# A change to a kernel

A Trainium2 kernel in Tile. Each change is traced through the code before it is run; then its result is given, and at the end why.

## The inputs

From the reference program:

~~~python
D_MODEL = 1024
BATCH = 1
SEQ = 2048
DEPTH = 1
N_MIXERS = 3
NORM_EPS = 1e-6
RW_HEAD = 64
RW_HEADS = D_MODEL // RW_HEAD
RW_WIDTH = RW_HEADS * RW_HEAD
RW_DECAY_RANK = 64
RW_AAA_RANK = 64
RW_VRES_RANK = 32
RW_GN_EPS = 64e-5
SSD_EXPAND = 2
SSD_WIDTH = SSD_EXPAND * D_MODEL
SSD_HEAD = 64
SSD_HEADS = SSD_WIDTH // SSD_HEAD
SSD_GROUPS = 8
SSD_STATE = 128
SSD_CONV = 4
SSD_CHUNK = 128
SSD_CONV_DIM = SSD_WIDTH + 2 * SSD_GROUPS * SSD_STATE
SB_HEAD = 64
SB_HEADS = D_MODEL // SB_HEAD
SB_WIDTH = SB_HEADS * SB_HEAD
SB_BLOCK = 128
SB_SCALE = 1.0 / math.sqrt(SB_HEAD)
kernel_name = "hybrid_rwkv7_ssd_stickbreak_trunk"
_drawn_inputs = setup_inputs
def setup_inputs(seed: int = 0) -> dict:
    key = jax.random.key(seed)
    kx, k0, k1, k2, k3 = jax.random.split(key, 5)
    inputs = {"x": jax.random.normal(kx, (BATCH, SEQ, D_MODEL), jnp.float32)}
    inputs.update(_rwkv_params(k0, "l0_", value_residual=False))
    inputs.update(_mamba2_params(k1, "l1_"))
    inputs.update(_stickbreak_params(k2, "l2_"))
    inputs.update(_rwkv_params(k3, "l3_", value_residual=True))
    return inputs
def setup_inputs(seed=0):
    import zlib
    import numpy as np
    out = dict(_drawn_inputs(seed))
    spreads = {}
    factors = {'l0_w_up': 5.356, 'l0_k_k': 2.77, 'l0_gn_w': 2.712, 'l0_gn_b': 8.0}
    for name, (base, spread) in spreads.items():
        noise = np.random.default_rng([zlib.crc32(name.encode()), seed]).standard_normal(out[name].shape)
        drawn = base * np.exp(spread * noise) if base else spread * noise
        out[name] = __import__('jax').numpy.asarray(drawn.astype(out[name].dtype))
    for name, factor in factors.items():
        out[name] = (out[name] * factor).astype(out[name].dtype)
    return out
~~~

## The kernel

This version passes the check below. Parts that the changes do not touch are left out, as marked.

~~~python
import math
from collections import deque
from contextlib import ExitStack
import concourse.bass as bass
import concourse.tile as tile
from concourse import mybir
F32 = mybir.dt.float32
F32R = mybir.dt.float32r
I32 = mybir.dt.int32
BF16 = mybir.dt.bfloat16
AF = mybir.ActivationFunctionType
ALU = mybir.AluOpType
AX = mybir.AxisListType
PSUM = bass.MemoryType.PSUM
DRAM = bass.MemoryType.DRAM
P = 128
D = 1024
NCT = D // P
HEADS = 16
N = 64
NP = 8
L = 32
TB = 256
NC = TB // L
NORM_EPS = 1e-6
F, BG, EV, EV0, GWE, BNE, LOW, SLOW, FAST, INV, INVC = (2, 4), 1.6, (0, 0, 0), (0, 0, 0), 0, 0, 36, 0.7, 1.3, (8, 10), 0.5
LIM = 1.0
INL = (0, 0, 3, 3, 3, 0, 0, 0)
INA, INB = (0, 0, 0, 4, 3, 3, 3, 1), (0, 0, 4, 2, 2, 2, 0, 1)
PEE = mybir.EngineType.PE
MANUAL = {PEE, mybir.EngineType.DVE, mybir.EngineType.Activation, mybir.EngineType.Pool}
GN_EPS = 64e-5
PARAMS = ("norm", "mu_r", "mu_w", "mu_k", "mu_v", "mu_a", "mu_g", "w0", "a0", "k_k", "k_a", "r_k")
PI = {n: i for i, n in enumerate(PARAMS)}
def rwkv7_kernel(ctx, tc, a, T):
    nc = tc.nc
    NB = T // TB
    NT = T // P
    NCH = T // L
    mul, add, sub = ALU.mult, ALU.add, ALU.subtract
    def stt(out, in0, s, in1, op0, op1):
        return nc.vector.scalar_tensor_tensor(out=out, in0=in0, scalar=s, in1=in1, op0=op0, op1=op1)
    def tt(out, in0, in1, op):
        return nc.vector.tensor_tensor(out=out, in0=in0, in1=in1, op=op)
    def ts(out, in0, s1, s2, op0, op1=None):
        if op1 is None:
            nc.vector.tensor_scalar(out=out, in0=in0, scalar1=s1, scalar2=None, op0=op0)
        else:
            nc.vector.tensor_scalar(out=out, in0=in0, scalar1=s1, scalar2=s2, op0=op0, op1=op1)
    def act(out, in_, f, **k):
        nc.scalar.activation(out, in_, f, **k)
    cpool = ctx.enter_context(tc.tile_pool(name="cpool", bufs=1))
    dram = ctx.enter_context(tc.tile_pool(name="dram", bufs=1, space=DRAM))
    consts = cpool.tile([P, 192], F32, name="consts")
    nc.sync.dma_start(consts, a["consts"])
    ident = consts[:, 0:128]
    mask = consts[:, 128:192]
    prm = cpool.tile([P, len(PARAMS), NCT], F32, name="prm")
    nc.sync.dma_start(prm, a["params"])
    def pr(n, i):
        return prm[:, PI[n], i : i + 1]
    dprm = cpool.tile([P, 4, NCT], F32, name="dprm")
# ... lines 63 to 66 left out
    rstd = cpool.tile([P, NT], F32, name="rstd")
    v_d = dram.tile([T, D], F32, name="v_d")
    vc_d = dram.tile([T, D], F32, name="vc_d")
    g_d = dram.tile([T, D], F32, name="g_d")
    lo_d = [dram.tile([P, TB], F32, name=f"lo_d{b}") for b in range(NB)]
    up_d = dram.tile([NP, P, 2, P], F32, name="up_d")
    mkr_d = [dram.tile([P, 2, NCT, TB], F32, name=f"mkr_d{b}") for b in range(NB)]
    bn_d = [dram.tile([2, P, HEADS], F32, name=f"bn_d{b}") for b in range(NB)]
    wo_d = lambda p: mkr_d[2 + p // 4].rearrange("p k c t -> p (k c t)")[:, p % 4 * D : p % 4 * D + D]
    pl_d = [dram.tile([P, NC, NP], F32, name=f"pl_d{b}") for b in range(NB)]
    sm_d = [dram.tile([P, 2, NC, NP, 64], F32, name=f"sm_d{b}") for b in range(NB)]
    bt_d = [dram.tile([P, NC // 2, 2, NP, 64], F32, name=f"bt_d{b}") for b in range(NB)]
    def split(hi, lo, x, eng=None):
        nc.scalar.copy(hi, x)
        (eng or nc.vector).tensor_tensor(out=lo, in0=x, in1=hi.bitcast(F32), op=sub)
    def rsqrt(pool, out, x, shape, nm):
        y = pool.tile(shape, F32, name=nm + "y", tag="rq", bufs=3)
        t = pool.tile(shape, F32, name=nm + "t", tag="rq", bufs=3)
        h = pool.tile(shape, F32, name=nm + "h", tag="rq", bufs=3)
        ts(y.bitcast(I32), x.bitcast(I32), -0.5, 1597463007.0, mul, add)
        ts(h, x, -0.5, None, mul)
        for it in range(3):
            tt(t, y, y, mul)
            tt(t, t, h, mul)
            stt(y if it < 2 else out, t, 1.5, y, add, mul)
    mixp = ctx.enter_context(tc.tile_pool(name="mixp", bufs=1))
    wpool = ctx.enter_context(tc.tile_pool(name="wpool", bufs=4 * NCT))
    def wtile(nm, shape, dt=F32R):
        return wpool.tile(shape, dt, name=nm, tag="w")
    def stager(pool, n, bufs, tag="stage"):
        def f(nm):
            return pool.tile([P, n], F32, name=nm, tag=tag, bufs=bufs)
        f.n, f.ahead = n, bufs
        return f
    def load_w(src, nm, stage, eng=lambda i: None):
        hi, lo, st = [], [], []
        k = D // stage.n
        def load(i):
            st.append(stage(f"{nm}s{i}"))
            nc.sync.dma_start(st[i], src[i // k * P : (i // k + 1) * P, i % k * stage.n : (i % k + 1) * stage.n])
        def ahead(n):
            while len(st) < min(n, k * NCT):
                load(len(st))
        def step(i):
            ct, q = divmod(i, k)
            if q == 0:
                hi.append(wtile(f"{nm}h{ct}", [P, D]))
                lo.append(wtile(f"{nm}l{ct}", [P, D]))
            ahead(i + stage.ahead)
            sl = slice(q * stage.n, (q + 1) * stage.n)
            split(hi[ct][:, sl], lo[ct][:, sl], st[i], eng(i))
# ... lines 118 to 121 left out
        hi, lo, st = [], [], []
        n = 512 // P
        def ahead(n_):
            while len(st) < min(n_, NP * NCT // n):
                p, q = divmod(len(st), NCT // n)
                st.append(stage(f"{nm}s{len(st)}").rearrange("p (c n) -> p c n", n=P))
                nc.sync.dma_start(st[-1], src[n * P * q : n * P * (q + 1), p * P : (p + 1) * P].rearrange("(c p) n -> p c n", p=P))
        def step(i):
            p, q = divmod(i, NCT // n)
            if q == 0:
                hi.append(wtile(f"{nm}h{p}", [P, NCT, P]))
                lo.append(wtile(f"{nm}l{p}", [P, NCT, P]))
            ahead(i + stage.ahead)
            sl = slice(q * n, (q + 1) * n)
            split(hi[p][:, sl], lo[p][:, sl], st[i])
        ahead(stage.ahead)
        return ((lambda c, p: hi[p][:, c]), (lambda c, p: lo[p][:, c])), [lambda i=i: step(i) for i in range(NP * NCT // n)]
    def do(steps, lo=0, hi=1):
        for x in steps[int(lo * len(steps)) : int(hi * len(steps))]:
            x()
    def load_mix(k, mix, b, pool=False, n=NCT // 2):
        hi, lo = mix
        for x in range(0, NCT, n):
            nc.sync.dma_start(lo[:, x : x + n].bitcast(F32), mkr_d[b][:, k, x : x + n])
        def step(x):
            raw = lo[:, x].bitcast(F32)
            nc.scalar.copy(hi[:, x], raw)
            (nc.gpsimd if pool and x % 2 else nc.vector).tensor_tensor(out=lo[:, x], in0=raw, in1=hi[:, x].bitcast(F32), op=sub)
        return [lambda x=x: step(x) for x in range(NCT)]
    def passes(lh, ll, rh, rl):
        for ct in range(NCT):
            for k, (x, y) in enumerate(((lh, rh), (lh, rl), (ll, rh))):
                yield x(ct), y(ct), ct == 0 and k == 0, ct == NCT - 1 and k == 2
    def gate(rows, ns, ps, pool, nm):
        go = pool.tile([P, 512], F32, name=f"go{nm}", tag="vo", bufs=3)
        act(go, ps, AF.Tanh, scale=0.5)
        stt(go, go, 1.0, ps, add, mul)
        nc.sync.dma_start(g_d[rows, ns], go)
    def urgent():
        return tc.high_priority(offset=100000)
# ... lines 162 to 164 left out
    half = lambda h: slice(64 * h, 64 * h + 64)
    stat, dk, xs = [], [], []
    def load_c(ch):
        g, c = divmod(ch, NC)
        nc.sync.dma_start(stat[ch % len(stat)], sm_d[g][:, :, c])
        for h in range(2):
            nc.sync.dma_start(dk[ch % len(dk)][half(h), h], bt_d[g][half(c % 2), c // 2, h])
    def load_v(ch):
        x = xs[ch % len(xs)]
        for h in range(2):
            nc.gpsimd.memset(x[bu(h), h], 0.0)
            nc.sync.dma_start(x[kv(h), h],
                              vc_d[ch * L : (ch + 1) * L, 512 * h : 512 * h + 512].rearrange("t (p n) -> t p n", n=N))
    pls, bns, ys, misc, bank, evs, more = {}, {}, {}, [], [None] * 4, list(EV0), [None]
    first = [0]
    live = lambda w: misc[0][:, 256 * w : 256 * w + 256].rearrange("p (q n) -> p q n", q=4)
    def new_y(t):
        ys[t] = more[0](t)
    def load_g(g):
        o = 512 + 64 * (g % 2)
        pls[g] = misc[0][:, o : o + 64].rearrange("p (c e) -> p c e", e=NP)
        o = 640 + 32 * (g % 3)
        bns[g] = misc[0][:, o : o + 32].rearrange("p (c e) -> p c e", e=NP)
        for h in range(2):
            nc.sync.dma_start(pls[g][half(1 - h)], pl_d[g][half(h)])
            nc.sync.dma_start(bns[g][half(h)], bn_d[g].rearrange("q (c t) h -> t (q c) h", t=64)[:, :, NP * h : NP * h + NP])
    def decay(ch):
        g, c = divmod(ch, NC)
        for h in range(2):
            H = half(1 - h)
            nc.gpsimd.tensor_tensor(out=dk[ch % len(dk)][H, h], in0=ident[H, None, H].broadcast_to([64, NP, N]),
                                    in1=pls[g][H, c, :, None].broadcast_to([64, NP, N]), op=mul)
    def ev(i, h):
        return nc.vector.tensor_copy if h < evs[i] else nc.scalar.copy
    def r_state(ch, w):
        st, x, y = stat[ch % len(stat)], xs[ch % len(xs)], bank[w][:, ch % 2]
        for p in range(4):
            for h in range(2):
                nc.tensor.matmul(y[half(h), p], st[:, h, 4 * w + p], x[:, h, 4 * w + p], start=(p == 0), stop=(p == 3),
                                 tile_position=(0, 64 * h))
        gs = live(w)
        with urgent():
            for h in range(2):
                nc.scalar.copy(gs[bu(h)], y[kv(h)])
    def r_u(ch, w):
        st, x, gs = stat[ch % len(stat)], xs[ch % len(xs)], live(w)
        for p in range(4):
            for h in range(2):
                rb = bu(h)
                nc.tensor.matmul(bank[2][rb, p], st[rb, h, 4 * w + p, ca], gs[rb, p], start=True, stop=True,
                                 tile_position=(rb.start, rb.start))
        with urgent():
            for h in range(2):
                ev(0, h)(x[bu(h), h, 4 * w : 4 * w + 4], bank[2][bu(h)])
    def r_d(ch, w):
        if ch + 1 == NCH:
            return
        d, x = dk[ch % len(dk)], xs[ch % len(xs)]
        dp = bank[3]
        for p in range(4):
            for h in range(2):
                nc.tensor.matmul(dp[half(1 - h), p], d[:, h, 4 * w + p], x[:, h, 4 * w + p], start=True, stop=True,
                                 tile_position=(0, 64 * (1 - h)))
        with urgent():
            for h in range(2):
                ev(1, h)(xs[(ch + 1) % len(xs)][half(1 - h), h, 4 * w : 4 * w + 4], dp[half(1 - h)])
    def r_y(ch, w):
        st, x, c = stat[ch % len(stat)], xs[ch % len(xs)], ch % 4
        for p in range(4):
            for h in range(2):
                rb = bu(h)
                nc.tensor.matmul(bank[w][rb, ch % 2, p], st[rb, h, 4 * w + p, cr], x[rb, h, 4 * w + p], start=False,
                                 stop=(p == 3), skip_group_check=True, tile_position=(rb.start, rb.start))
        t = ch // 4
        if c == 0 and w == 0:
            new_y(t)
        with urgent():
            for h in range(2):
                o = 64 * h + L * (c % 2)
                ev(2, h)(ys[t][o : o + L, c // 2, 4 * w : 4 * w + 4], bank[w][bu(h), ch % 2])
    def chunk(ch, state, fill):
        g, c = divmod(ch, NC)
        if c == 2 and g + 1 < NB:
            load_g(g + 1)
        r_state(ch, 0)
# ... lines 250 to 256 left out
            load_v(ch + 2)
        if ch + 3 < NCH:
            load_c(ch + 3)
            decay(ch + 3)
        r_u(ch, 0)
        fill(1)
        r_state(ch, 1)
# ... lines 264 to 268 left out
        fill(3)
    dense, evacs, turned, served, al = deque(), deque(), set(), [0.0, 0.0], {}
    eng = lambda i: nc.gpsimd if i else nc.vector
    def fill(n):
        served[0] = min(served[0], 6) + n * (FAST if len(dense) > 2 * LOW else 1 if len(dense) > LOW else SLOW)
        while served[0] > 0 and dense:
            dense.popleft()[0]()
            served[0] -= 1
    def drain(key):
        while any(x[1] == key for x in dense):
            dense.popleft()[0]()
    def tail(t):
# ... lines 281 to 285 left out
        st, out = {}, []
        part = lambda c: (slice(None), c // 2, slice(4 * (c % 2), 4 * (c % 2) + 4))
        def step(us):
            return lambda fn: out.append((us, fn))
        def sml(nm):
            return al["sml"](f"{nm}{t}")
        def load_bonus(k):
            st["v", k] = v = al["v"](f"v{t}_{k}")
            r0 = t * P + 64 * k
            for h in range(2):
                nc.sync.dma_start(v[half(h)], v_d[r0 : r0 + 64, 512 * h : 512 * h + 512].rearrange("t (p n) -> t p n", n=N))
        def scale_bonus(k):
            nc.gpsimd.tensor_tensor(out=st["v", k], in0=st["v", k], in1=bc(bn[:, k]), op=mul)
        def square(c):
            st["sq", c] = al["sq"](f"sq{t}_{c}")
            act(st["sq", c], y[part(c)], AF.Square)
        @step(0.1)
        def _():
            st["var"], st["rst"] = sml("var"), sml("rst")
            load_bonus(0)
            load_bonus(1)
            square(0)
            square(1)
        for c in range(4):
            @step(0.4)
            def _(c=c):
                nc.vector.tensor_reduce(st["var"][part(c)], st["sq", c], AX.X, add)
                if c < 2:
                    square(c + 2)
# ... lines 315 to 317 left out
        def _():
            var = st["var"]
            st["rg"], st["rm"] = sml("g"), sml("m")
            ts(var, var, 1.0 / N, GN_EPS, mul, add)
            ts(st["rg"].bitcast(I32), var.bitcast(I32), -0.5, 1597463007.0, mul, add)
            rs_ts(var, var, -0.5, mul)
        for it in range(3):
            @step(al["newton"])
            def _(it=it):
                var, g, m = st["var"], st["rg"], st["rm"]
                rs_tt(m, g, g)
                rs_tt(m, m, var)
                rs_ts(m, m, 1.5, add)
                rs_tt(g if it < 2 else st["rst"], m, g)
        for k in range(2):
            out.append((0.1, lambda k=k: scale_bonus(k)))
        out.extend([(None, None), (0.6, lambda: None)] * al["wait"])
        def norm(c):
            x, i = y[part(c)], part(c)[2]
            tt(x, x, bc(st["rst"][part(c)]), mul)
            eng(GWE).tensor_tensor(out=x, in0=x, in1=al["gw"][:, i], op=mul)
        def bonus(c):
            x = y[part(c)]
            eng(BNE).tensor_tensor(out=x, in0=x, in1=st["v", c // 2][:, part(c)[2]], op=add)
        def gating(c):
            x, i = y[part(c)], part(c)[2]
            tt(x, x, al["gb"][:, i], add)
            tt(x, x, st["g", c // 2][:, i], mul)
        def transpose(k):
            if k == 0:
                drain(t - 2)
                st["oh"], st["ol"] = (al["o"](f"o{x}{t}") for x in "hl")
            else:
                turned.add(t)
            st["ps", k] = ps = al["yt"](f"yt{t}{k}")
            for j in range(4):
                nc.tensor.transpose(ps[:, j], y[:, k, 2 * j : 2 * j + 2].rearrange("p x n -> p (x n)"), ident)
        def load_gate(k):
            st["g", k] = g = al["gt"](f"gt{t}{k}")
            r0 = t * P + 64 * k
            for h in range(2):
                nc.sync.dma_start(g[half(h)], g_d[r0 : r0 + 64, 512 * h : 512 * h + 512].rearrange("t (p n) -> t p n", n=N))
        turn = lambda k: st["ps", k].rearrange("p j (h t) -> p h j t", h=2)
        four = lambda z, k: z[:, :, 64 * k : 64 * k + 64].rearrange("p (h j) t -> p h j t", h=2)
        def high(k):
            nc.scalar.copy(four(st["oh"], k), turn(k))
        def rest(k):
            tt(four(st["ol"], k), turn(k), four(st["oh"], k).bitcast(F32), sub)
        def load_x(n, q):
            o = n * 512 + q * 256
            st["x", n, q] = yp.tile([P, 256], F32, name=f"xr{t}{n}{q}", tag="xr", bufs=3)
            nc.sync.dma_start(st["x", n, q], a["x"][orow, o : o + 256])
        def mm(n, ct, k):
            ns = slice(n * 512, (n + 1) * 512)
            if ct == 0 and k == 0:
                while len(evacs) > 2:
                    evacs.popleft()[1]()
                st[n] = sps.tile([P, 512], F32, name=f"ops{t}{n}", tag="dense", bufs=3)
                load_x(n, 0)
                load_x(n, 1)
            ps, oh, ol = st[n], st["oh"], st["ol"]
            l, r = ((oh, wo[0]), (oh, wo[1]), (ol, wo[0]))[k]
            nc.tensor.matmul(ps, l[:, ct], r(ct, ns), start=(ct == 0 and k == 0), stop=(ct == NCT - 1 and k == 2))
            if ct == NCT - 1 and k == 2:
                evacs.append((0.4, lambda: store(n, 0)))
                evacs.append((0.4, lambda: store(n, 1)))
        def store(n, q):
            x, o = st["x", n, q], n * 512 + q * 256
            stt(x, st[n][:, q * 256 : q * 256 + 256], 0.5, x, mul, add)
            nc.sync.dma_start(a["out"][orow, o : o + 256], x)
        out.append((0.0, lambda: (load_gate(0), load_gate(1))))
        for c in range(4):
            out.append((0.7, lambda c=c: norm(c)))
            out.append((0.4, lambda c=c: bonus(c)))
            out.append((0.7, lambda c=c: gating(c)))
        cut = len(out)
        for k in range(2):
            out.extend([(None, None), (0, lambda k=k: transpose(k)), (None, None), (0, lambda k=k: high(k))])
            if k == 1:
                out.append((0.7, lambda: rest(0)))
        out.append((0.7, lambda: rest(1)))
        out.append((0.0, lambda: dense.extend((lambda n=n, ct=ct, k=k: mm(n, ct, k), t)
                                              for n in range(2) for ct in range(NCT) for k in range(3))))
        return out[:cut], out[cut:]
    def inversion(g, z, tmp):
        def load():
            for h in range(2):
                nc.sync.dma_start(z[half(h)], sm_d[g][bu(h), h, :, :, ca].rearrange("s c p t -> (c p) s t"))
        def step(j):
            n = L - 1 - j
            t3 = tmp()[:, 0 : j * n].rearrange("p (s t) -> p s t", t=n)
            tt(t3, z[:, 0:j, j : j + 1].broadcast_to([P, j, n]), z[:, j : j + 1, j + 1 :].broadcast_to([P, j, n]), mul)
            tt(z[:, 0:j, j + 1 :], z[:, 0:j, j + 1 :], t3, add)
            if j == 1:
                nc.vector.memset(z.rearrange("p s t -> p (s t)")[:, 0 : L * L : L + 1], 1.0)
                for h in range(2):
                    nc.sync.dma_start(sm_d[g][bu(h), h, :, :, ca].rearrange("s c p t -> (c p) s t"), z[half(h)])
        return [load] + [lambda j=j: step(j) for j in range(L - 2, 0, -1)]
    with ExitStack() as p0:
        mix = p0.enter_context(tc.tile_pool(name="mix", bufs=1))
        mixa, mixb = ([(mix if m == "a" else mixp).tile([P, NCT, TB], F32R, name=f"mix{m}{x}", tag=m + x) for x in "hl"]
                      for m in "ab")
        bcs = [None]
        def make_bc(b, nm):
            ps = ops.tile([P, TB], F32, name=f"bcp{nm}{b}", tag="bcp")
            for q in range(2):
                dg = hp.tile([P, P], F32, name=f"dg{nm}{b}{q}", tag="dg", bufs=1)
                ts(dg, ident, rstd[:, 2 * b + q : 2 * b + q + 1], None, mul)
                nc.tensor.matmul(ps[:, q * P : (q + 1) * P], ones, dg, start=True, stop=True)
            bc = hp.tile([P, TB + 1], F32, name=f"bc{nm}{b}", tag="bc")
# ... lines 428 to 434 left out
        def make_h(b, ct, bc, nm):
            x = hp.tile([P, TB + 1], F32, name=f"x{nm}{b}{ct}", tag="x")
            if b == 0:
                nc.gpsimd.memset(x[:, 0:1], 0.0)
                nc.sync.dma_start(x[:, 1:], a["xT"][ct * P : (ct + 1) * P, 0:TB])
            else:
                nc.sync.dma_start(x, a["xT"][ct * P : (ct + 1) * P, b * TB - 1 : (b + 1) * TB])
            h = hp.tile([P, TB + 1], F32, name=f"h{nm}{b}{ct}", tag="h")
            stt(h, x, pr("norm", ct), bc, mul, mul)
            dx = hp.tile([P, TB], F32, name=f"dx{nm}{b}{ct}", tag="dx")
            tt(dx, h[:, 0:TB], h[:, 1:], sub)
            return h, dx, x[:, 0:TB]
        def proj(ps, *k):
            for x, y, first, last in passes(*k):
                nc.tensor.matmul(ps, x, y, start=first, stop=last)
        with ExitStack() as pa:
            hp = pa.enter_context(tc.tile_pool(name="hp", bufs=2))
            ops = pa.enter_context(tc.tile_pool(name="ops", bufs=1, space=PSUM))
            sp = pa.enter_context(tc.tile_pool(name="sp", bufs=2))
            cp = pa.enter_context(tc.tile_pool(name="cp", bufs=1))
            pps = pa.enter_context(tc.tile_pool(name="pps", bufs=3, space=PSUM))
            ones = cp.tile([P, P], F32, name="ones")
            nc.gpsimd.memset(ones, 1.0)
            def stats(b):
                ms = cp.tile([P, 2, 2], F32, name=f"ms{b}", tag="ms")
# ... lines 460 to 465 left out
                ms2 = cp.tile([P, 2], F32, name=f"msb{b}", tag="ms2")
# ... lines 467 to 474 left out
            wls = [[cp.tile([P, NCT, P], F32R, name=nm + x) for x in "hl"] for nm in ("own", "bef")]
# ... lines 476 to 483 left out
            def split_up():
                for q in range(2):
                    ups = stage(f"ups{q}")
                    nc.sync.dma_start(ups, a["up"][:, 512 * q : 512 * q + 512])
                    parts = [sp.tile([P, 512], F32R, name=f"up{x}{q}", tag="vo", bufs=3) for x in "hl"]
                    split(*parts, ups, nc.gpsimd)
                    for i in range(2):
                        for j, x in enumerate(parts):
                            nc.sync.dma_start(up_d[4 * q : 4 * q + 4, half(i ^ j), i].rearrange("k p n -> p k n"),
                                              x[half(i)].bitcast(F32).rearrange("p (k n) -> p k n", n=P))
            wv = wg = None
            for b in range(NB):
                (mvh, mvl), (mgh, mgl) = mixa, mixb
                lps = pps.tile([P, TB], F32, name=f"lps{b}", tag="lps", bufs=1)
                for ct in range(NCT):
                    h, dx, xt = make_h(b, ct, bc, "a")
                    hh = hp.tile([P, TB + 1], F32R, name=f"hh{b}{ct}", tag="hh")
                    hl = hp.tile([P, TB + 1], F32R, name=f"hl{b}{ct}", tag="hl", bufs=1)
# ... lines 502 to 510 left out
                    for i, nm in enumerate("kr"):
                        mo = hp.tile([P, TB], F32, name=f"mo{nm}{b}{ct}", tag="mo")
# ... lines 513 to 522 left out
                lo = sp.tile([P, TB], F32, name=f"lo{b}", tag="lo", bufs=1)
# ... lines 524 to 531 left out
                for n in range(2):
                    for q in range(2):
                        rows, ns = slice((2 * b + q) * P, (2 * b + q + 1) * P), slice(n * 512, (n + 1) * 512)
                        ps = pps.tile([P, 512], F32, name=f"vps{b}{q}{n}", tag="vg")
                        proj(ps, lambda c: mvh[:, c, q * P : (q + 1) * P], lambda c: mvl[:, c, q * P : (q + 1) * P],
                             lambda c: wv[0](c, ns), lambda c: wv[1](c, ns))
                        vo = sp.tile([P, 8, N], F32, name=f"vo{b}{q}{n}", tag="vo", bufs=3)
                        nc.scalar.copy(vo, ps.rearrange("p (h n) -> p h n", n=N))
                        nc.sync.dma_start(v_d[rows, ns].rearrange("t (h n) -> t h n", n=N), vo)
                        mn = sp.tile([P, 8], F32, name=f"mn{b}{q}{n}", tag="mn")
                        nc.vector.tensor_reduce(mn, vo, AX.X, add)
                        ts(mn, mn, 1.0 / N, None, mul)
                        vc = sp.tile([P, 8, N], F32, name=f"vc{b}{q}{n}", tag="vo", bufs=3)
# ... lines 545 to 552 left out
                for n in range(2):
                    for q in range(2):
                        rows, ns = slice((2 * b + q) * P, (2 * b + q + 1) * P), slice(n * 512, (n + 1) * 512)
                        ps = pps.tile([P, 512], F32, name=f"gps{b}{q}{n}", tag="vg")
# ... lines 557 to 559 left out
        with ExitStack() as pb:
            def pool(n, bufs, **k):
                return pb.enter_context(tc.tile_pool(name=n, bufs=bufs, reuse_waits="tile", **k))
            tp, kp, sm = pool("tp", 5), pool("kp", 9), pool("sm", 1)
            kps, aps_ = pool("kps", 2, space=PSUM), pool("aps", 1, space=PSUM)
            selb = sm.tile([80, NP * P], BF16, name="selb")
            for q in range(2):
                qs = slice(q * 512, (q + 1) * 512)
                s = kp.tile([P, 512], F32, name=f"sels{q}", tag="mt", bufs=2)
                nc.scalar.dma_start(s[0:80], a["sel"][:, qs])
                nc.scalar.copy(selb[:, qs], s[0:80])
            rmask = sm.tile([P, NC, L], BF16, name="rmask")
            nc.gpsimd.memset(rmask, 1.0)
            nc.gpsimd.memset(rmask[:, :, 0:1], 0.0)
            rsT = sm.tile([80, TB], BF16, name="rsT")
            nc.gpsimd.memset(rsT, 0.0)
            C = -0.5 * math.exp(-0.5)
            hsel = sm.tile([P, 2, 32], F32, name="hsel")
            nc.sync.dma_start(hsel.rearrange("p i c -> p (i c)"), a["hsel"])
            cb = sm.tile([P, 1], F32, name="cb")
# ... lines 580 to 583 left out
            def product(nm, b, p, **k):
                return pairs[nm](p)[:, :, p % 2] if b == NB - 1 else kp.tile([P, NC, 64], F32, name=f"{nm}{b}{p}", **k)
            def store(dst, x, nm, b, p, rows):
                if b == NB - 1 and p % 2:
                    nc.sync.dma_start(dst[:, :, p - 1 : p + 1].rearrange("r c e n -> r c (e n)"),
                                      pairs[nm](p)[rows].rearrange("r c e n -> r c (e n)"))
                elif b < NB - 1:
                    nc.sync.dma_start(dst[:, :, p], x[rows])
            def k_proj(b, p):
                if p == 0:
                    st["ss", b] = aps_.tile([P, 2, TB], F32, name=f"ssp{b}", tag="ssp")
                sl = slice(p * P, (p + 1) * P)
                mh, ml = mixb if b else mixa
                ps = kps.tile([P, 2, TB], F32, name=f"kps{b}{p}", tag="kr")[:, 0]
                proj(ps, lambda c: wk[0](c, sl), lambda c: wk[1](c, sl), lambda c: mh[:, c], lambda c: ml[:, c])
                yield
                k = kp.tile([P, TB], F32, name=f"k{b}{p}", tag="k")
                nc.scalar.copy(k, ps)
                sq = tp.tile([P, TB], F32, name=f"sq{b}{p}", tag="sq", bufs=2)
                act(sq, ps, AF.Square, scale=pr("k_k", p))
                ks[b, p], sqs[b, p] = k, sq
            def sums(dst, src, b, p0):
                for p in range(p0, p0 + 2):
                    i, j = divmod(p, 4)
                    nc.tensor.matmul(dst[32 * j : 32 * j + 32, 0], hsel[:, i], src.pop((b, p)), start=(i == 0), stop=(i == 1),
                                     tile_position=(0, 32 * j))
            def save(bank, b, nm):
                c = tp.tile([P, TB], F32, name=f"{nm}c{b}", tag="t")
                with urgent():
                    nc.scalar.copy(c, bank[:, 0])
                return c
            def tokenmajor(c, bank):
                for q in range(2):
                    nc.tensor.transpose(bank[:, 1, q * P : (q + 1) * P], c[:, q * P : (q + 1) * P], ident)
                return bank[:, 1].rearrange("p (q j x) -> p q j x", q=2, j=4)[:, :, :, 0:4]
            def rs_a(b):
                tr = tokenmajor(st["ssc"], st["ss", b])
                ss = sm.tile([P, 2, 16], F32, name=f"ss{b}", tag="ss", bufs=2)
                with urgent():
                    ts(ss.rearrange("p q (j x) -> p q j x", x=4), tr, 2.0, 2e-24, mul, ALU.max)
                    rs = sm.tile([P, 2, 16], F32, name=f"rsk{b}", tag="ss", bufs=2)
                    rsqrt(sm, rs, ss, [P, 2, 16], f"rk{b}")
                st["rs", b] = rs
            def rs_b(b):
                rs = st.pop(("rs", b))
                tr = st.pop(("ss", b))[:, 0]
                for q in range(2):
                    nc.tensor.transpose(tr[0:16, q * P : (q + 1) * P], rs[:, q], ident)
                r1 = tp.tile([P, TB], F32, name=f"r1{b}", tag="t")[0:16]
                r2 = tp.tile([P, TB], F32, name=f"r2{b}", tag="t").bitcast(BF16)[0:16, 0:TB]
                with urgent():
                    nc.scalar.copy(rsT[0:16], tr[0:16])
                    tt(r1, tr[0:16], rsT[0:16], sub)
                    nc.scalar.copy(r2, r1)
                    nc.scalar.copy(rsT[32:48], r2)
                    tt(rsT[64:80], r1, r2, sub)
            def bn_new(b):
                st["bn", b] = aps_.tile([P, 2, TB], F32, name=f"bnp{b}", tag="bnp")
            def bn_save(b):
                sums(st["bn", b], us, b, 6)
                st["bnc"] = save(st["bn", b], b, "bn")
            def bn_out(b):
                tr = tokenmajor(st["bnc"], st.pop(("bn", b)))
                bn = sm.tile([P, 2, HEADS], F32, name=f"bn{b}", tag="ss", bufs=2)
                for h in range(2):
                    nc.vector.tensor_copy(bn[:, :, 8 * h : 8 * h + 8].rearrange("p q (i j) -> p q i j", j=4),
                                          tr.rearrange("p q j (i h) -> p q h i j", h=2)[:, :, h])
                nc.sync.dma_start(bn_d[b].rearrange("q p h -> p q h"), bn)
            def load_lo(b):
                raw = tp.tile([P, TB], F32, name=f"lor{b}", tag="t")
                nc.sync.dma_start(raw, lo_d[b])
                return raw
            def split_lo(b, raw):
                x = sm.tile([P, 3, TB], F32R, name=f"lo{b}", tag="lo")
                for i in range(2):
                    nc.scalar.copy(x[half(i), i], raw[half(i)])
                for i in range(2):
                    tt(x[half(i), 2], raw[half(i)], x[half(i), i].bitcast(F32), sub)
                    nc.scalar.copy(x[half(1 - i), i], raw[half(i)])
                st["lo", b] = x
                st["pl", b] = sm.tile([P, NC, NP], F32, name=f"plast{b}", tag="plast", bufs=2)
            def load_up(p):
                up = sm.tile([P, 2, P], F32R, name=f"up{p}", tag="up", bufs=2)
                st.setdefault("up", deque()).append(up)
                nc.sync.dma_start(up.bitcast(F32), up_d[p % NP])
            def chain_a(b, p):
# ... lines 670 to 672 left out
                def t_(nm):
                    return tp.tile([P, TB], F32, name=f"{nm}{b}{p}", tag="t")
                up = st["up"].popleft()
                st["wa"] = aps_.tile([P, 2, TB], F32, name=f"wa{b}{p}", tag="wa0")
                wup = [st["wa"][:, 0], aps_.tile([P, TB], F32, name=f"wa1_{b}{p}", tag="wa1")]
# ... lines 678 to 689 left out
                u = tp.tile([P, TB], F32, name=f"u{b}{p}", tag="u", bufs=3)
# ... lines 691 to 694 left out
                e = tp.tile([P, NC, L + 1], F32, name=f"e{b}{p}", tag="e", bufs=2)
# ... lines 696 to 702 left out
            def chain_b(b, p):
                sl = slice(p * P, (p + 1) * P)
                rb = st.pop("wa")[:, 1] if b == NB - 1 else aps_.tile([P, 2, TB], F32, name=f"rb{b}{p}", tag="yb")[:, 0]
# ... lines 706 to 712 left out
                bk = kp.tile([P, NC, 64], F32, name=f"bk{b}{p}", tag="rk", bufs=4)
# ... lines 714 to 719 left out
            def r_proj(b, p, ps):
                mh, ml = mixb if b == NB - 1 else mixa
                mm = list(passes(lambda c: wr[0](c, p), lambda c: wr[1](c, p), lambda c: mh[:, c], lambda c: ml[:, c]))
                st["rps"] = ps
                for i in range(2):
                    for x, y, first, last in mm[12 * i : 12 * i + 12]:
                        nc.tensor.matmul(ps, x, y, start=first, stop=last)
                    yield
            def chain_c():
                b, p, ra, bk, e, u, ps = *st.pop("c"), st.pop("rps")
                tt(ra[:, :, cr], c3(ps), e[:, :, 1:], mul)
                stt(u, ps, pr("r_k", p), u, mul, mul)
                for h in range(2):
                    store(sm_d[b][half(1 - h), h], ra, "ra", b, p, half(h))
                st["m"] = b, p, ra, bk
            def r_psum(b, p):
                return kps.tile([P, 2, TB], F32, name=f"rps{b}{p}", tag="kr")[:, 0]
            def prod_t():
                if "t" not in st:
                    return
                b, p, bk = st.pop("t")
                ps = aps_.tile([P, NC // 2, P], F32, name=f"tps{b}{p}", tag="mt")
                for i in range(NC // 2):
                    nc.tensor.transpose(ps[:, i], bk[:, 2 * i : 2 * i + 2].rearrange("p q n -> p (q n)"), ident)
                bo = product("bo", b, p, tag="mt", bufs=2)
                with urgent():
                    nc.scalar.copy(bo, ps.rearrange("p i (h n) -> p (i h) n", h=2))
                store(bt_d[b].rearrange("r i h e n -> r (i h) e n"), bo, "bo", b, p, slice(None))
            def prod_m():
                if "m" not in st:
                    return
                b, p, ra, bk = st.pop("m")
                ps = aps_.tile([P, NC, 64], F32, name=f"mps{b}{p}", tag="mt")
                for c in range(NC):
                    for h in range(2):
                        H = half(h)
                        nc.tensor.matmul(ps[H, c], bk[H, c], ra[H, c], start=True, stop=True, tile_position=(64 * h, 64 * h))
                nc.gpsimd.tensor_tensor(out=bk, in0=bk, in1=st["pl", b][:, :, p : p + 1].broadcast_to([P, NC, 64]), op=mul)
                st["t"] = b, p, bk
                mo = product("mo", b, p, tag="mt", bufs=2)
                with urgent():
                    tt(mo, ps, mask[:, None].broadcast_to([P, NC, 64]), mul)
                for h in range(2):
                    store(sm_d[b][half(h), h], mo, "mo", b, p, half(h))
            def preload():
                misc.append(wtile("misc", [P, D], F32))
                aux = wtile("aux", [P, D], F32)
                al["gw"] = aux[:, 0:512].rearrange("p (h n) -> p h n", n=N)
                al["gb"] = aux[:, 512:1024].rearrange("p (h n) -> p h n", n=N)
                al["aux"] = iter(misc[0][:, x : x + 16].rearrange("p (k h) -> p k h", k=2) for x in range(736, 1024, 16))
                nc.sync.dma_start(aux, a["gn_wb"])
                stat.extend(wtile(f"stat{i}", [P, 2, NP, 64], F32) for i in range(4))
                dk.extend(wtile(f"dk{i}", [P, 2, NP, 64], F32) for i in range(4))
                xs.extend(wtile(f"x{i}", [P, 2, NP, N], F32) for i in range(3))
                y0 = [wtile(f"y0{t}", [P, 2, NP, N], F32) for t in range(3)]
                more[0] = lambda t: y0[t]
                for h in range(2):
                    nc.gpsimd.memset(xs[0][half(1 - h), h], 0.0)
                load_v(0)
                load_c(0)
            inv = deque()
            def take(q, n):
                for _ in range(min(n, len(q))):
                    q.popleft()()
            def step(b, p):
# ... lines 785 to 788 left out
                if p == 6:
                    raw = load_lo(b + 1)
                if b > 2 and p in (1, 3):
                    x = 2 * (b - 3) + (p == 3)
                    nc.scalar.dma_start(wo_d(x), a["w_out"][x * P : (x + 1) * P])
                if final and b + 2 == NB:
                    preload()
                def k_next():
                    for n in st["kn"]:
                        kn.append(k_proj(b + 1, n))
                        next(kn[-1])
                        break
# ... lines 801 to 808 left out
                if p == 1 and b > 0:
                    z = sm.tile([P, L, L], F32, name=f"z{b}", tag="z")
                    inv.extend(inversion(b - 1, z, lambda: tp.tile([P, TB], F32, name=f"tm{b}", tag="t")))
# ... lines 812 to 898 left out
            with tc.manual_schedule(engines=MANUAL):
# ... lines 900 to 908 left out
                two = [mix.tile([P, 2, NC, 2, 64], F32, name=f"two{x}", tag="a" + x) for x in "hl"]
# ... lines 910 to 913 left out
                ud = kps.tile([P, 2, 4, N], F32, name="ud", tag="kr")
                bank[2], bank[3] = ud[:, 0], ud[:, 1]
                bank[0] = aps_.tile([P, 2, 4, N], F32, name="yb0", tag="yb")
                def last():
                    ga = st["ga"]
                    chain_c()
                    prod_t()
                    nc.sync.dma_start(pl_d[b - 1], st["pl", b - 1])
                    rs_b(b)
                    load_c(2)
                    take(mixes, NCT)
                    decay(0)
                    for _ in range(3):
                        next(ga, None)
                    for p in range(NP):
# ... lines 929 to 931 left out
                            bn_save(b - 1)
                        prod_m()
                        if p == 0:
                            decay(1)
                            bank[1] = aps_.tile([P, 2, 4, N], F32, name="yb1", tag="ssp")
                        if p == 2:
                            bn_out(b - 1)
# ... lines 939 to 942 left out
                        next(rs)
                        next(gb)
                        next(ga, None)
                        if p == 0:
                            decay(2)
                        wo_step(p - 1, 1)
                        yield
                        next(rs)
# ... lines 951 to 958 left out
                        if p + 1 < NP:
                            ga = chain_a(b, p + 1)
                            next(ga)
                        if p % 2 == 0 and p:
                            sums(st["bn", b], us, b, p - 2)
                        wo_step(p - 1, 3)
                        yield
                    nc.sync.dma_start(pl_d[b], st["pl", b])
                    prod_m()
                    wo_step(NP - 1, 0)
# ... lines 969 to 976 left out
                def wo_load(p):
                    for i in range(2):
                        wo_t[i].append(wtile(f"wo{'hl'[i]}{p}", [P, D]))
                    nc.sync.dma_start(wo_t[1][p].bitcast(F32), wo_d(p))
                def wo_step(p, i):
                    if p >= 0 and i == 0:
                        wo_load(p)
                    if p > 0 and i == 1:
                        wo_split(p - 1, 1)
                    if p >= 0 and i == 3:
                        wo_split(p, 0)
                def wo_split(p, q):
                    hi, lo = (wo_t[x][p][:, 512 * q : 512 * q + 512] for x in range(2))
                    split(hi, lo, lo.bitcast(F32))
                zv = sm.tile([P, 2, NP, N], F32, name="zv", tag="z")
                vs = iter((zv[:, 0], zv[:, 1]))
                al["sml"] = lambda nm: next(al["aux"])
                al["sq"] = lambda nm: tp.tile([P, 4, N], F32, name=nm, tag="sq", bufs=2)
                al["v"] = lambda nm: next(vs)
                al.update(rs=nc.vector, newton=0.8, wait=0)
                al["o"] = lambda nm: mixp.tile([P, 2, NCT, P], F32R, name=nm, tag="b" + nm[1])[:, 0]
                al["yt"] = lambda nm: aps_.tile([P, 4, P], F32, name=nm, tag="wa0")
                al["gt"] = lambda nm: kp.tile([P, NP, N], F32, name=nm, tag="rk", bufs=4)
                early = deque()
                def fill_last(i):
                    next(steps)
                    us = 0
                    while early:
                        if early[0][0] is None:
                            early.popleft()
                            if us:
                                break
                        elif us + early[0][0] > LIM:
                            break
                        else:
                            us += early[0][0]
                            early.popleft()[1]()
                steps = last()
                for p in range(NP + 1):
                    chunk(p, lambda: None, fill_last)
                    if p == NP // 2:
                        for x in tail(0):
                            early.extend(x)
                r_d(NP, 1)
                r_y(NP, 1)
                while early:
                    fn = early.popleft()[1]
                    if fn:
                        fn()
    with ExitStack() as p1:
        def pool(n, bufs, **k):
            return p1.enter_context(tc.tile_pool(name=n, bufs=bufs, reuse_waits="tile", **k))
        c1, yp = pool("c1", 1), pool("yp", 1)
        sps, tps = pool("sps", 1, space=PSUM), pool("tps", 1, space=PSUM)
        for w in range(2):
            bank[w] = sps.tile([P, 2, 4, N], F32, name=f"ybank{w}")
        bank[2] = sps.tile([P, 4, N], F32, name="ubank")
        bank[3] = sps.tile([P, 4, N], F32, name="dp")
        work = deque()
        evs[:] = EV
        al.update(rs=nc.gpsimd, newton=0, wait=2)
        al["sml"] = lambda nm: yp.tile([P, 2, NP], F32, name=nm, tag="sml", bufs=8)
        al["sq"] = lambda nm: yp.tile([P, 4, N], F32, name=nm, tag="big", bufs=4)
        al["v"] = lambda nm: yp.tile([P, NP, N], F32, name=nm, tag="v", bufs=4)
        al["o"] = lambda nm: yp.tile([P, NCT, P], F32R, name=nm, tag=nm[:2], bufs=2)
        al["yt"] = lambda nm: tps.tile([P, 4, P], F32, name=nm, tag="tps")
        al["gt"] = lambda nm: yp.tile([P, NP, N], F32, name=nm, tag="gt", bufs=2)
        def background(us):
            served[1] = min(served[1] + us, us)
            fresh = True
# ... lines 1047 to 1056 left out
        def more_y(t):
            while t > 5 and t - 3 not in turned:
                background(1)
            return yp.tile([P, 2, NP, N], F32, name=f"y{t}", tag="y", bufs=3)
        more[0], first[0] = more_y, NC + 1
        with tc.manual_schedule(engines=MANUAL):
# ... lines 1063 to 1065 left out
            z = c1.tile([P, L, L], F32, name="z_")
            tm = c1.tile([P, 4 * N], F32, name="tm_")
# ... lines 1068 to 1074 left out
            def after(i):
                if i % 2:
                    background(BG)
                fill(F[i % 2])
# ... lines 1079 to 1097 left out
def layout(inputs, np):
    f = lambda k: np.asarray(inputs[k], dtype=np.float32) if inputs[k].dtype != np.float32 else np.asarray(inputs[k])
    x = f("x")[0]
    T = x.shape[0]
# ... lines 1102 to 1132 left out
def kernel(**inputs):
# ... lines 1134 to 1137 left out
    T = arrays["x"].shape[0]
    nc = bacc.Bacc("TRN2", target_bir_lowering=False, num_devices=1)
    a = {n: nc.dram_tensor(n, v.shape, mybir.dt.from_np(v.dtype), kind="ExternalInput").ap() for n, v in arrays.items()}
    a["out"] = nc.dram_tensor("out", (T, D), F32, kind="ExternalOutput").ap()
# ... lines 1142 to 1146 left out
~~~

## The check

Each version is built for the chip and then run in the instruction-level simulator with its race detector on. The run must end, and the outputs must be finite and agree with the reference within bounds. A version can fail by a data race, a semaphore race, a deadlock, NaN or inf, wrong values, a read of memory that it has not written, or a refusal by the build. The simulator fills memory that was never written with NaN and refuses most reads of bytes that still belong to an earlier tile. Tile gives a tile its slot at its first write; tiles of one tag take their slots in the order in which the code first writes them, while other ready work may be reordered; a deadlock over slots is found when the kernel is built.

## Change 1, to the kernel above

~~~diff
--- before.py
+++ after.py
@@ -25,6 +25,7 @@
 NORM_EPS = 1e-6
 F, BG, EV, EV0, GWE, BNE, LOW, SLOW, FAST, INV, INVC = (2, 4), 1.6, (0, 0, 0), (0, 0, 0), 0, 0, 36, 0.7, 1.3, (8, 10), 0.5
 LIM = 1.0
+TURN = 1e-9
 INL = (0, 0, 3, 3, 3, 0, 0, 0)
 INA, INB = (0, 0, 0, 4, 3, 3, 3, 1), (0, 0, 4, 2, 2, 2, 0, 1)
 PEE = mybir.EngineType.PE
@@ -188,12 +189,6 @@
         for h in range(2):
             nc.sync.dma_start(pls[g][half(1 - h)], pl_d[g][half(h)])
             nc.sync.dma_start(bns[g][half(h)], bn_d[g].rearrange("q (c t) h -> t (q c) h", t=64)[:, :, NP * h : NP * h + NP])
-    def decay(ch):
-        g, c = divmod(ch, NC)
-        for h in range(2):
-            H = half(1 - h)
-            nc.gpsimd.tensor_tensor(out=dk[ch % len(dk)][H, h], in0=ident[H, None, H].broadcast_to([64, NP, N]),
-                                    in1=pls[g][H, c, :, None].broadcast_to([64, NP, N]), op=mul)
     def ev(i, h):
         return nc.vector.tensor_copy if h < evs[i] else nc.scalar.copy
     def r_state(ch, w):
@@ -225,9 +220,12 @@
             for h in range(2):
                 nc.tensor.matmul(dp[half(1 - h), p], d[:, h, 4 * w + p], x[:, h, 4 * w + p], start=True, stop=True,
                                  tile_position=(0, 64 * (1 - h)))
+        g, c = divmod(ch, NC)
         with urgent():
             for h in range(2):
-                ev(1, h)(xs[(ch + 1) % len(xs)][half(1 - h), h, 4 * w : 4 * w + 4], dp[half(1 - h)])
+                H = half(1 - h)
+                tt(xs[(ch + 1) % len(xs)][H, h, 4 * w : 4 * w + 4], dp[H],
+                   pls[g][H, c, 4 * w : 4 * w + 4, None].broadcast_to([64, 4, N]), mul)
     def r_y(ch, w):
         st, x, c = stat[ch % len(stat)], xs[ch % len(xs)], ch % 4
         for p in range(4):
@@ -257,7 +255,6 @@
             load_v(ch + 2)
         if ch + 3 < NCH:
             load_c(ch + 3)
-            decay(ch + 3)
         r_u(ch, 0)
         fill(1)
         r_state(ch, 1)
@@ -392,10 +389,7 @@
             out.append((0.7, lambda c=c: gating(c)))
         cut = len(out)
         for k in range(2):
-            out.extend([(None, None), (0, lambda k=k: transpose(k)), (None, None), (0, lambda k=k: high(k))])
-            if k == 1:
-                out.append((0.7, lambda: rest(0)))
-        out.append((0.7, lambda: rest(1)))
+            out.extend([(None, None), (TURN, lambda k=k: transpose(k)), (None, None), (0, lambda k=k: high(k)), (0.7, lambda k=k: rest(k))])
         out.append((0.0, lambda: dense.extend((lambda n=n, ct=ct, k=k: mm(n, ct, k), t)
                                               for n in range(2) for ct in range(NCT) for k in range(3))))
         return out[:cut], out[cut:]
@@ -754,7 +748,6 @@
                     for h in range(2):
                         H = half(h)
                         nc.tensor.matmul(ps[H, c], bk[H, c], ra[H, c], start=True, stop=True, tile_position=(64 * h, 64 * h))
-                nc.gpsimd.tensor_tensor(out=bk, in0=bk, in1=st["pl", b][:, :, p : p + 1].broadcast_to([P, NC, 64]), op=mul)
                 st["t"] = b, p, bk
                 mo = product("mo", b, p, tag="mt", bufs=2)
                 with urgent():
@@ -774,7 +767,10 @@
                 y0 = [wtile(f"y0{t}", [P, 2, NP, N], F32) for t in range(3)]
                 more[0] = lambda t: y0[t]
                 for h in range(2):
-                    nc.gpsimd.memset(xs[0][half(1 - h), h], 0.0)
+                    H = half(1 - h)
+                    nc.gpsimd.memset(xs[0][H, h], 0.0)
+                    for x in dk:
+                        nc.gpsimd.tensor_copy(x[H, h], ident[H, None, H].broadcast_to([64, NP, N]))
                 load_v(0)
                 load_c(0)
             inv = deque()
@@ -922,7 +918,6 @@
                     rs_b(b)
                     load_c(2)
                     take(mixes, NCT)
-                    decay(0)
                     for _ in range(3):
                         next(ga, None)
                     for p in range(NP):
@@ -932,7 +927,6 @@
                             bn_save(b - 1)
                         prod_m()
                         if p == 0:
-                            decay(1)
                             bank[1] = aps_.tile([P, 2, 4, N], F32, name="yb1", tag="ssp")
                         if p == 2:
                             bn_out(b - 1)
@@ -943,8 +937,6 @@
                         next(rs)
                         next(gb)
                         next(ga, None)
-                        if p == 0:
-                            decay(2)
                         wo_step(p - 1, 1)
                         yield
                         next(rs)
@@ -996,7 +988,7 @@
                 al.update(rs=nc.vector, newton=0.8, wait=0)
                 al["o"] = lambda nm: mixp.tile([P, 2, NCT, P], F32R, name=nm, tag="b" + nm[1])[:, 0]
                 al["yt"] = lambda nm: aps_.tile([P, 4, P], F32, name=nm, tag="wa0")
-                al["gt"] = lambda nm: kp.tile([P, NP, N], F32, name=nm, tag="rk", bufs=4)
+                al["gt"] = lambda nm: kp.tile([P, NP, N], F32, name=nm, tag="mt", bufs=2)
                 early = deque()
                 def fill_last(i):
                     next(steps)
@@ -1006,7 +998,7 @@
                             early.popleft()
                             if us:
                                 break
-                        elif us + early[0][0] > LIM:
+                        elif us + early[0][0] > LIM or early[0][0] is TURN and i != 2:
                             break
                         else:
                             us += early[0][0]
~~~

### Trace

1. The hunks in order.
 - `TURN = 1e-9` is added as a scheduling cost.
 - `decay` is deleted; it filled `dk[..][half(1-h), h]` with identity times `pls`.
 - In `r_d`, the copy from `dp` to `xs` becomes a `tt` multiply by `pls[g][H, c, 4w:4w+4, None]`.
 - The call `decay(ch + 3)` in `chunk` goes.
 - In `tail`, the order becomes transpose, high, rest for each k.
 - In `prod_m`, the Pool multiply of `bk` by `pl` goes.
 - `preload` writes identity blocks into the four `dk` tiles (tag "w").
 - `decay(0)`, `decay(1)` and `decay(2)` go from `last`.
 - `al["gt"]` moves from tag "rk" (4 slots) to "mt" (2 slots) in `kp`.
 - `fill_last` stops before a TURN entry unless `i == 2`.

2. Is the algebra the same? Before, row n of the new state was pl[n]·S[n] from `ident * pls`, plus the sum over tokens of (bk·pl)[n]·x. Now `dp` holds S[n] plus the sum of bk[n]·x, and the `tt` multiplies row n by pl[n]. `pls[g][half(1 - h)]` comes from `pl_d[g][half(h)]`, and the output rows are `half(1 - h)`, so key rows match. Head columns `4w:4w+4` match the p index of `dp`, and the chunk index `c` is that of `ch`, as `decay(ch)` used. Both multiplies went and one came: no double or missing factor. The factor is constant along each output row, so all terms of one sum scale together and relative rounding is unchanged, even where bk is large.

3. Operands of the new `tt`: `dp[H]` is [64, 4, 64] in PSUM, the broadcast is [64, 4, 64] in SBUF, and the output is SBUF. Only one input is in PSUM, which matters because the Trainium skill's PSUM page says a second PSUM input reads as zeros. All start at partition 0 or 64, and only one tensor input is in SBUF, so the Vector hang rule about two SBUF inputs does not apply.

4. Does the bank sharing become a collision? In the first phase `bank[2], bank[3] = ud[:, 0], ud[:, 1]`, that is 2·4·64·4 = 2048 bytes, one bank. `ev(0, h)` with EV0 = 0 reads `bank[2]` on ScalarE, and VectorE now reads `bank[3]`. The PSUM page warns that even reads of two engines collide on one bank and quadrant. Both are views of the one tile `ud`, and Tile serializes same-bank pairs of two engines within a tensor. Later, `ubank` and `dp` are separate tiles, so separate banks.

5. Is `pls` still live when read? Slot: `512 + 64 * (g % 2)`. `load_g(g + 1)` is emitted at c == 2 of group g and overwrites group g−1. The calls `r_d(NP, 1)` and `r_y(NP, 1)` after the loop suggest that w = 1 trails into the next chunk. Then r_d(7,1) is emitted in chunk 8, c = 0; load_g(2) comes in chunk 10. The overwrite follows the last reader, and the dependency tracking on `misc` orders it. For chunk 0 the load had to precede the old `decay(0)`; `r_d(0)` comes later than that call. The load of group 0 itself is on a line left out.

6. Who writes the identity half of `dk`? `load_c` writes only `dk[..][half(h), h]`, and the new `tensor_copy` writes `x[H, h]` with H = half(1-h): disjoint, all 8 head columns filled. No other printed line writes there, so one write serves every reuse of the four tiles. GpSimd touches only SBUF. `ident[H, None, H]` is the 64×64 diagonal block, from `consts`. The old `decay` calls 0, 1, 2 and ch+3 covered all chunks; all four are gone, so no printed caller of the deleted name remains.

7. Can the earlier first writes of `dk[1..3]` deadlock on tag "w"? There are 32 slots: wk 16 and wr 16 at that time. `preload` creates 1 + 1 + 4 + 4 + 3 + 3 = 16 tiles, matching the 16 of wk. wk tiles are [P, D] per ct and every `k_proj` uses all of them, so all are released by the last one. The Pool memset of `xs[0]` needed such a slot at the same point already; the copies wait for the same final projection, whose matmuls need nothing from the copies. `wo` takes two slots per p as `wr[..](c, p)` frees two. `load_c(2)` stood early in `last`, so chiefly `dk[3]` moves forward. The total never exceeds 32.

8. With the `prod_m` multiply gone, `prod_t` transposes `bk` straight from its chain_b contents; the mps matmuls only read it. `pl_d` is still stored from `st["pl", b]`. No reader lost its wait.

9. `gt` in "mt" of `kp`: [P, 8, 64] F32 is the size of `product`'s tile. For b == NB-1 `product` returns `pairs`, so the last printed mt tiles are those of block NB-2, written at the start of `last` and released by their store DMAs. tail(0) needs exactly two gt tiles. No space growth, and no later mt writer to block.

10. Transposes sharing "wa0" with `chain_a`: does a `yt` tile land inside the life of `wa`? `early` starts after chunk 4, leaving chunks 5 to 8, at most 16 fills if there are four per chunk. With LIM 1.0, norm 0.7, bonus 0.4 and gating 0.7 cannot pair (1.1 or 1.4), so 12 fills go to them; Newton at 0.8 takes three; the start 0.1+0.4+0.4 and then 0.4+0.4 take two more. That is 17 before hidden entries, over 16. So the TURN entries are reached in the final `while early` loop, after every chain_a and chain_b. There the order is transpose(0), high(0), rest(0), transpose(1), and so on.

11. Is the new order safe with one slot? The old order emitted `rest(0)`, a reader of yt0, after transpose(1), which takes the same single slot. The new order puts both readers before it, in both "wa0" and "tps". `rest(k)` still follows `high(k)`, which it reads. `early[0][0] is TURN` compares one global object, after the None test, so it works as intended. `background` is partly left out; the printed costs alter only pacing, and `turned.add(t)` still happens in transpose(1).

12. WAR on the state: `xs[(ch+1) % 3][H, h]` is now written by VectorE; `load_v` writes `bu(h)` and `kv(h)` rows, and tracking of the persistent tile orders older matmul readers. The product of each half w precedes r_state(ch+1, w) in the code.

13. Weighing: no fault followed from the printed lines. The riskiest new access is the VectorE read of `pls` and `dp` in `r_d`; the `g % 2` slots with load_g at c == 2, and the single `ud` tile, close it. The remaining doubt is slot timing in hidden lines. The forecast is a pass.

Verdict before the run: it passes the check (chance of passing: 87 in 100).

### Result

The version passed the check. It also gave the right result on a Trainium2 chip.

## Why change 1 passed

A near version deadlocked:

~~~text
DeadlockException: Deadlock detected!
Tile gt50_17057 (needed by I-17058, InstDMACopy from kernel.py::355) is waiting for a slot of tag 'gt' of pool 'yp' (bufs=2); all of that tag's slots are held by gt40_16484, gt41_16487.
Tile v6_0_17476 (needed by I-17477, InstDMACopy from kernel.py::292) is waiting for a slot of tag 'v' of pool 'yp' (bufs=4); all of that tag's slots are held by v4_0_16339, v4_1_16342, v5_0_16912, v5_1_16915.
Tile yt31_16171 (needed by I-16172, InstMatmult from kernel.py::350) is waiting for a slot of tag 'tps' of pool 'tps' (bufs=1); all of that tag's slots are held by yt30_16098.
[cut]
~~~

From that version to this one:

~~~diff
--- before.py
+++ after.py
@@ -26,4 +26,5 @@
 F, BG, EV, EV0, GWE, BNE, LOW, SLOW, FAST, INV, INVC = (2, 4), 1.6, (0, 0, 0), (0, 0, 0), 0, 0, 36, 0.7, 1.3, (8, 10), 0.5
 LIM = 1.0
+TURN = 1e-9
 INL = (0, 0, 3, 3, 3, 0, 0, 0)
 INA, INB = (0, 0, 0, 4, 3, 3, 3, 1), (0, 0, 4, 2, 2, 2, 0, 1)
@@ -389,8 +390,5 @@
         cut = len(out)
         for k in range(2):
-            out.extend([(None, None), (0, lambda k=k: transpose(k)), (None, None), (0, lambda k=k: high(k))])
-            if k == 1:
-                out.append((0.7, lambda: rest(0)))
-        out.append((0.7, lambda: rest(1)))
+            out.extend([(None, None), (TURN, lambda k=k: transpose(k)), (None, None), (0, lambda k=k: high(k)), (0.7, lambda k=k: rest(k))])
         out.append((0.0, lambda: dense.extend((lambda n=n, ct=ct, k=k: mm(n, ct, k), t)
                                               for n in range(2) for ct in range(NCT) for k in range(3))))
@@ -1001,5 +999,5 @@
                             if us:
                                 break
-                        elif us + early[0][0] > LIM:
+                        elif us + early[0][0] > LIM or early[0][0] is TURN and i != 2:
                             break
                         else:
~~~

The weak point is the one-slot tag "tps". `rest(k)` on VectorE is the last reader of `yt`, so `transpose(1)` cannot write until `rest(0)` has run. The rule comes from the code and the message: a slot's release must not lie behind work that waits for the slot's next user.

In the near version the list ran `transpose(0)`, `high(0)`, `transpose(1)`, `high(1)`, `rest(0)`. The message shows that wait: yt31 waits for the one "tps" slot, held by yt30. The part of it printed here does not name the instruction closing the cycle. Likely it is the new `tt` in `r_d`: PE and VectorE are both in `tc.manual_schedule(engines=MANUAL)`, so a `dp` matmul emitted after `transpose(1)` stays behind it on PE, and its `tt`, emitted before `rest(0)`, stays ahead of it on VectorE. The waits on "gt" and "v" are likely consequences.

The starting kernel had the same late `rest(0)`. With `EV` all 0, `ev(1, h)` put that evacuation on `nc.scalar.copy`, so VectorE's order held no such `r_d` read.

The present list puts `rest(k)` straight after `high(k)`. Both readers of yt30 are emitted before `transpose(1)`, so the release needs nothing later on PE.

The trace in hindsight. The forecast was right. Step 11 decided it: `high(0)` and `rest(0)`, both readers, now precede `transpose(1)` on the single slot. It did not join this to the move of the evacuation to VectorE, noted in steps 4 and 12, which likely is what made the old order deadlock. Step 10's 17 rounds recount as 2 + 3 + 12, but its limit of 16 assumes four fills in each of chunks 5 to 8, and part of `chunk` is left out. Step 5 infers the trailing w = 1 half and leaves group 0's load to an unprinted line. The pass settles step 13's doubt about slot timing for the build, and the chip run gave the right result.

To carry over. When a PSUM evacuation moves to another engine under a manual schedule, check each one-slot tag whose last reader sits on that engine: that reader should be emitted before the slot's next writer, with no wait ahead of it on work queued behind that writer.
